# A change to a kernel

A Trainium2 kernel in raw Bass. Each change is traced through the code before it is run; then its result is given, and at the end why.

## The inputs

From the reference program:

~~~python
D_MODEL = 1024
BATCH = 1
SEQ = 256
DEPTH = 1
CHUNK = 64
HGRN_HEADS = 4
HGRN_DK = 128
HGRN_DV = 128
HGRN_WIDTH = HGRN_HEADS * HGRN_DK
HGRN_VWIDTH = HGRN_HEADS * HGRN_DV
HGRN_BLOCK = 16
HGRN_F_MIN = 1e-30
MLA_HEADS = 4
MLA_Q_RANK = 256
MLA_KV_RANK = 128
MLA_NOPE = 128
MLA_ROPE = 64
MLA_V = 128
MLA_QK = MLA_NOPE + MLA_ROPE
ROPE_THETA = 10000.0
Q_BLOCK = 128
MASK_VALUE = -1e30
S5_GROUPS = 32
S5_GROUP_CH = 16
S5_STATE = 64
S5_WIDTH = S5_GROUPS * S5_GROUP_CH
S5_DT_MIN = 0.001
S5_DT_MAX = 0.1
LRU_WIDTH = 512
LRU_BLOCKS = 8
LRU_BLOCK_W = LRU_WIDTH // LRU_BLOCKS
LRU_CONV = 4
LRU_C = 8.0
N_BRANCH = 4
BRANCH_WIDTH = 512
N_EXPERTS = 32
TOP_K = 4
EXPERT_FF = 1024
SWIGLU_ALPHA = 1.702
SWIGLU_LIMIT = 7.0
EXPERT_BLOCK = 256
DEEPNORM_ALPHA = (2.0 * DEPTH) ** 0.25
DEEPNORM_BETA = (8.0 * DEPTH) ** -0.25
LN_EPS = 1e-5
RMS_EPS = 1e-6
D_IN = sum(IN_SPLITS)
IN_OFFSETS = tuple(int(v) for v in np.cumsum(IN_SPLITS)[:-1])
~~~

The reference program's inputs, by name, type and shape:

~~~text
x: float32 [1, 256, 1024]
positions: int32 [1, 256]
w_in: float32 [1, 1024, 8128]
b_gate: float32 [1, 4, 1024]
hgrn_lb_logits: float32 [1, 512]
hgrn_norm_w: float32 [1, 512]
mla_q_norm_w: float32 [1, 256]
mla_wq_b: float32 [1, 256, 768]
mla_kv_norm_w: float32 [1, 128]
mla_wkv_b: float32 [1, 128, 1024]
s5_a_re: float32 [1, 32, 64]
s5_a_im: float32 [1, 32, 64]
s5_log_dt: float32 [1, 32]
s5_b_re: float32 [1, 32, 64, 16]
s5_b_im: float32 [1, 32, 64, 16]
s5_c_re: float32 [1, 32, 16, 64]
s5_c_im: float32 [1, 32, 16, 64]
s5_d: float32 [1, 32, 16]
s5_w_glu: float32 [1, 512, 512]
s5_b_glu: float32 [1, 512]
lru_conv_w: float32 [1, 4, 512]
lru_conv_b: float32 [1, 512]
lru_wa: float32 [1, 8, 64, 64]
lru_ba: float32 [1, 512]
lru_wx: float32 [1, 8, 64, 64]
lru_bx: float32 [1, 512]
lru_a_param: float32 [1, 512]
w_branch: float32 [1, 4, 512, 1024]
w_out: float32 [1, 1024, 1024]
ln1_w: float32 [1, 1024]
ln1_b: float32 [1, 1024]
ln2_w: float32 [1, 1024]
ln2_b: float32 [1, 1024]
router_w: float32 [1, 1024, 32]
router_b: float32 [1, 32]
moe_w1: float32 [1, 32, 1024, 2048]
moe_b1: float32 [1, 32, 2048]
moe_w2: float32 [1, 32, 1024, 1024]
moe_b2: float32 [1, 32, 1024]
~~~

## The kernel

This version passes the check below. Parts that the changes do not touch are left out, as marked.

~~~python
from contextlib import ExitStack
import numpy as np
import concourse.bass as bass
from concourse import mybir
ALU = mybir.AluOpType
ACT = mybir.ActivationFunctionType
F32 = mybir.dt.float32
I32 = mybir.dt.int32
U8 = mybir.dt.uint8
U32 = mybir.dt.uint32
X = mybir.AxisListType.X
P = 128
SEQ = 256
D = 1024
KD = D // P
# ... lines 16 to 47 left out
R1 = 8
# ... lines 49 to 60 left out
def weight_stream():
    s = [("lx", 0), ("lx", 1), ("su", 0), ("su", 1), ("lg", 0), ("lg", 1), ("cq", 0)]
# ... lines 63 to 70 left out
COL = {"lx": LX, "lg": LG, "su": SU, "cq": CQ, "ckv": CKV, "gl": GL, "hf": HF, "hq": HQ, "hi": HI, "hg": HG}
STREAM = weight_stream()
PROJ = [c for c in STREAM if c[0] in COL]
# ... lines 74 to 79 left out
def encoder_layer(nc, A, out, dbg=None):
    with ExitStack() as ctx:
        def sb(name, shape, dt=F32):
            return ctx.enter_context(nc.sbuf_tensor(name, shape, dt))
        def sem(name):
            return ctx.enter_context(nc.semaphore(name))
        banks = ctx.enter_context(nc.psum_tensor("banks", [P, 8, 512], F32))
        bank = [banks[:, i, :] for i in range(8)]
        ring = sb("ring", [P, NSLOT * SLOT])
        merge_gate = ring[:, R1 * SLOT:].rearrange("p (c t) -> p c t", t=SEQ)
        ident = sb("ident", [P, P])
        ones = sb("ones", [P, P])
# ... lines 92 to 103 left out
        acc_xT = sb("acc_xT", [P, 2 * KD, SEQ])
        acc, xT = acc_xT[:, 0:KD, :], acc_xT[:, KD:, :]
# ... lines 106 to 108 left out
        def at(off, *shape):
            n = int(np.prod(shape))
            assert off + n <= ARENA, (off, shape, ARENA)
            v = arena[:, off:off + n]
            if len(shape) == 1:
                return v
            names = "abcd"[:len(shape)]
            return v.rearrange(f"p ({' '.join(names)}) -> p {' '.join(names)}", **dict(zip(names[1:], shape[1:])))
        class At:
            def __init__(self, base):
                self.o = base
            def __call__(self, *shape):
                v = at(self.o, *shape)
                self.o += int(np.prod(shape))
# ... lines 123 to 139 left out
        lx = m(4, SEQ + 4)
# ... lines 141 to 151 left out
        hg_s = m(2, HEADS, P)
        hg_x = m(HEADS, P)
        hg_sq = [m(512), m(512)]
        hg_rs = [m(512), m(512)]
        second = m.o
        m = At(second)
        cq = m(2, SEQ)
        ckv = m(SEQ)
        sq = m(3, SEQ)
        rst = m(2, SEQ)
        qn = m(4, SEQ)
        kn = m(4, SEQ)
        vv = m(2, 512)
        rp1, rp2 = m(2, SEQ), m(2, SEQ)
        tA, tB = m(2, SEQ), m(2, SEQ)
        m_tmp = tA.rearrange("p a b -> p (a b)")
        hg_v, hg_g = m(2, 512), m(4 * SEQ)
        wa = sb("wa", [P, 4, P])
        wx = sb("wx", [P, 4, P])
        cos_p, sin_p = wa[:, 0:2, :].rearrange("p a b -> p (a b)"), wa[:, 2:4, :].rearrange("p a b -> p (a b)")
        ang = wx[:, 0:2, :].rearrange("p a b -> p (a b)")
        ang2 = wx[:, 2:4, :].rearrange("p a b -> p (a b)")
        qm1 = acc[:, 0:4, :]
        qm2 = acc[:, 4:8, :]
        probs = [rst[:, i, :] for i in range(2)]
        probsT = [sq.rearrange("p a b -> p (a b)")[:, i * SEQ:(i + 1) * SEQ].rearrange("p (a b) -> p a b", a=2) for i in range(2)]
        rows = sb("rows", [P, P])
# ... lines 179 to 185 stand in the diff
        y_acc = m(2, D)
        ln_w, ln_b = m(D), m(D)
        b1_all = m(512)
        hT = at(m.o, KD, SEQ)
        xg = m(KD, 2 * CAP)
        cmp_at = m.o
        g1, g2, g3 = m(512), m(512), m(512)
        actT = m(4, P)
        y_pair = m(D)
        wselT = m(2, P)
        sel = m(2, 2 * CAP)
        wsel = m(2, P)
        esel = m(CAP)
        logits = m(2, NE)
        wfull, rank = m(2, NE + 1), m(2, NE + 1)
        member = m(2, NE)
        top = m(2, 8)
        b2_all = m(D)
        cmp = at(cmp_at, NITEM, 96)
        oneh = cmp.rearrange("p a b -> p (a b)")[:, 0:2 * TOPK * NE].rearrange("p (a b) -> p a b", b=NE)
        wTd = m(2, P)
        rb = m(NE)
        rw = m(KD, NE)
        item_off = m(NITEM)
        item_ef = m(NITEM)
        cand = m(3, 96)
        top_i = sb("top_i", [P, 2, 8], U32)
        item_e = sb("item_e", [1, 32], I32)
        x_res = y_acc
        ln2_w, ln2_b = sb("ln2_w", [P, D]), sb("ln2_b", [P, D])
        landed = [sem(f"landed{i}") for i in range(R1)]
# ... lines 217 to 223 stand in the diff
            s_psum smax_ready sexp_ready p_norm pT_psum pT_ready o_psum o_evac lbe_req lbe_ready lv_ready lv_psum lv_used mask_in hs_clear cross_ready
            ho_psum ho_sq hss_psum yA_ready merge_psum merge_used acc_ready xres_in ln_in h_ready
            hT_psum hT_act rw_in logit_psum rs_req rs_ready rb_in b_in topexp_req topexp_ready route_ready rank_psum wT_psum wT_ready esel_ready sel_ready member_ready mix_psum xg_psum xg_ready expert_chunk_used gmin_ready sig_ready act_ready at_psum at_ready ypair_vec ypair_act
            wsel_ready wselT_psum wselT_ready comb_psum comb_used ln2_in out_ready out_sent v_chain f_chain a_chain g_chain items_ready spilled reloaded
            """.split()
        S = {n: sem(n) for n in names}
        def v_(name, i=0, n=1):
            return vec[:, VR[name] + i:VR[name] + i + n]
# ... lines 232 to 238 stand in the diff
            n = int(np.prod(shape))
            v = ring[:, s * SLOT:s * SLOT + n]
            names = "abcd"[:len(shape)]
            return v.rearrange(f"p ({' '.join(names)}) -> p {' '.join(names)}", **dict(zip(names[1:], shape[1:])))
        w_in = A["w_in"].rearrange("(k p) n -> p k n", p=P)
        w1 = A["moe_w1"]
        w2 = A["moe_w2"]
        def chunk_source(c):
            if c[0] in COL:
                lo = COL[c[0]] + CW * c[1]
                w = 192 if c[0] == "ckv" else CW
                return (KD, w), w_in[:, :, lo:lo + w]
            if c[0] == "wglu":
                return (4, 512), A["s5_w_glu"].rearrange("(k p) n -> p k n", p=P)
            if c[0] == "wq":
                return (2, 768), A["mla_wq_b"].rearrange("(k p) n -> p k n", p=P)
            if c[0] == "wkv":
                return (1, 1024), A["mla_wkv_b"].rearrange("(k p) n -> p k n", p=P)
            if c[0] == "wb":
                return (4, 512), A["w_branch"][c[1]].rearrange("(k p) n -> p k n", p=P)[:, :, 512 * c[2]:512 * c[2] + 512]
            return (2, D), A["w_out"][256 * c[1]:256 * c[1] + 256, :].rearrange("(k p) n -> p k n", p=P)
        block = ctx.enter_context(nc.Block())
        def expert_source(e, c):
            if c < NW1:
                return w1[e, 256 * c:256 * c + 256, :].rearrange("(p k) n -> p (k n)", k=2)
            return w2[e, 512 * (c - NW1):512 * (c - NW1) + 512, :].rearrange("(p k) n -> p (k n)", k=4)
        def unit_of(i):
            return ring[:, i * UNIT:(i + 1) * UNIT]
        even_unit = [arena_unit, unit_of(0), unit_of(1)]
        odd_unit = [unit_of(2), unit_of(3), acc_xT.rearrange("p a b -> p (a b)")]
        each_unit = [unit_of(4), unit_of(5), yT[:, :, :, :].rearrange("p a b c -> p (a b c)")]
        def expert_unit(c, odd=0):
            if c >= NFIRST:
                return each_unit[c - NFIRST]
            return odd_unit[c] if odd else even_unit[c]
        def landed_of(c, odd=0):
            if c >= NFIRST:
                return each_landed[c - NFIRST]
            return odd_landed[c] if odd else even_landed[c]
        def landed_count(c, n, odd):
            if c >= NFIRST:
                return (n + 1) * 16
            return (n + 1) * 8 if odd else n * 8 + 16
        @block.sync
# ... lines 283 to 290 stand in the diff
                    sp.wait_ge(S["cross_ready"], 1)
                    load(0, 0, 0)
                if i >= R1:
                    sp.wait_ge(S["chunk_used"], i - R1 + 1)
                shape, src = chunk_source(c)
                sp.dma_start(slot(slot_of[c], *shape), src).then_inc(landed[i % R1], 16)
            sp.wait_ge(S["chunk_used"], used_up("wb", 1, 1))
            load(0, 0, 1)
            sp.wait_ge(S["chunk_used"], used_up("wb", 0, 1))
            load(0, 0, 2)
            sp.wait_ge(S["acc_ready"], 4)
            load(0, 0, 3)
            load(0, 0, 4)
            load(0, 0, 5)
            sp.wait_ge(S["chunk_used"], used_up("wo", 1))
            load(1, 1, 0)
            sp.wait_ge(S["chunk_used"], used_up("wo", 3))
            load(1, 1, 1)
            load(1, 1, 2)
            with sp.Fori(0, NPAIR - 1) as p:
                for odd in range(2):
                    n = p * 2 + odd
                    for c in range(NFIRST):
                        sp.wait_ge(S["expert_chunk_used"], n * NU + c + 1)
                        load(n + 2, odd, c)
                    for c in range(NFIRST, NU):
                        sp.wait_ge(S["expert_chunk_used"], n * NU + c + 1)
                        load(n + 1, 1 - odd, c)
            for c in range(NFIRST, NU):
                sp.wait_ge(S["expert_chunk_used"], (NE - 2) * NU + c + 1)
                load(NE - 1, 1, c)
            sp.wait_ge(S["items_ready"], 1)
            n_items = sp.value_load(item_e[0:1, NITEM:NITEM + 1], min_val=0, max_val=NITEM)
            with sp.If(n_items > 0):
                with sp.Fori(0, n_items) as j:
                    e = sp.value_load(item_e[0:1, bass.ds(j, 1)], min_val=0, max_val=NE - 1)
                    for c in range(NU):
                        sp.wait_ge(S["expert_chunk_used"], (j + NE - 1) * NU + c + 1)
                        load(e, 0, c)
            sp.wait_ge(S["out_ready"], 1)
            sp.dma_start(out[0][0:P, :], y_acc[:, 0, :]).then_inc(S["out_sent"], 16)
            for dh in range(2):
                sp.wait_ge(S["out_ready"], 2 + dh)
                sp.dma_start(out[0][P:2 * P, 512 * dh:512 * dh + 512], y_acc[:, 1, 512 * dh:512 * dh + 512]).then_inc(S["out_sent"], 16)
            sp.wait_ge(S["out_sent"], 48)
        @block.gpsimd
        def _(pool):
            g = [0]
            def link(ins):
# ... lines 340 to 349 stand in the diff
            nc.gpsimd.iota(iota_i[:, :], pattern=[[1, SEQ]], base=0, channel_multiplier=0).then_inc(S["iota_ready"], 1)
            nc.gpsimd.memset(wa[:, :, :], 0.0).then_inc(S["const_ready"], 1)
            nc.gpsimd.memset(wx[:, :, :], 0.0).then_inc(S["const_ready"], 1)
            link(nc.gpsimd.memset(blockmask[:, :], 1.0))
            link(nc.gpsimd.affine_select(out=blockmask[:, :], in_=blockmask[:, :], compare_op=ALU.is_ge, fill=0.0,
                                         base=0, pattern=[[-16, 8]], channel_multiplier=1))
            link(nc.gpsimd.affine_select(out=blockmask[:, :], in_=blockmask[:, :], compare_op=ALU.is_ge, fill=0.0,
                                         base=15, pattern=[[16, 8]], channel_multiplier=-1))
            link(nc.gpsimd.memset(headmask[:, :], 1.0))
            link(nc.gpsimd.affine_select(out=headmask[:, :], in_=headmask[:, :], compare_op=ALU.is_ge, fill=0.0,
                                         base=0, pattern=[[-32, HEADS]], channel_multiplier=1))
            link(nc.gpsimd.affine_select(out=headmask[:, :], in_=headmask[:, :], compare_op=ALU.is_ge, fill=0.0,
                                         base=31, pattern=[[32, HEADS]], channel_multiplier=-1))
            link(nc.gpsimd.memset(earlier[:, :], 1.0))
            nc.gpsimd.affine_select(out=earlier[:, :], in_=earlier[:, :], compare_op=ALU.is_gt, fill=0.0,
                                    base=0, pattern=[[1, P]], channel_multiplier=-1).then_inc(S["const_ready"], 1)
# ... lines 366 to 372 stand in the diff
            def link(ins):
                ac[0] += 1
                ins.then_inc(S["a_chain"], 1)
                act.wait_ge(S["a_chain"], ac[0])
            nvec = 0
            for name, src in (("a_re", "s5_a_re"), ("a_im", "s5_a_im"), ("hnorm", "hgrn_norm_w"), ("qnorm", "mla_q_norm_w"),
                              ("kvnorm", "mla_kv_norm_w"), ("dskip", "s5_d"), ("bglu", "s5_b_glu"), ("convw", "lru_conv_w"),
                              ("convb", "lru_conv_b"), ("ba", "lru_ba"), ("bx", "lru_bx"), ("apar", "lru_a_param"),
                              ("lb", "hgrn_lb_logits"), ("bgate", "b_gate")):
                n = A[src].shape[0]
                act.dma_start(rows[VR[name]:VR[name] + n, :], A[src]).then_inc(S["vec_in"], 16)
                nvec += 1
            assert nvec == 14
            act.dma_start(level_mask[:, :, :], A["level_mask"].rearrange("p (a b) -> p a b", b=P)).then_inc(S["mask_in"], 16)
            act.dma_start(inv_freq[:, :], A["inv_freq"]).then_inc(S["pos_in"], 16)
            act.dma_start(small[0:S5T, 0:2], A["s5_log_dt"]).then_inc(S["dt_in"], 16)
            proj_n = [0]
            def projected(c):
                i = proj_n[0]
                assert PROJ[i] == c, (PROJ[i], c)
                proj_n[0] += 1
                act.wait_ge(S["chunk_used"], STREAM.index(c) + 1)
                return bank[i % 2]
            def evac_gate(n):
                b = projected(("gl", n))
                for j in range(2):
# ... lines 399 to 405 stand in the diff
                    act.dma_start(tile_[p0:p0 + 64, :, p0:p0 + 64], A[src].rearrange("(i h) r c -> h r i c", h=2)[half]).then_inc(S["lru_in"], 16)
            act.dma_start(s_raw[:, 0, :].rearrange("p (a b) -> p a b", a=16), A["s5_b_re"].rearrange("(j q) c -> q j c", q=P)).then_inc(S["s5_in"], 16)
            act.dma_start(s_raw[:, 1, :].rearrange("p (a b) -> p a b", a=16), A["s5_b_im"].rearrange("(j q) c -> q j c", q=P)).then_inc(S["s5_in"], 16)
            act.dma_start(s_raw[:, 2, :].rearrange("p (a b) -> p a b", a=4), A["s5_c_re"].rearrange("(j q) c -> q j c", q=P)).then_inc(S["s5_in"], 16)
            act.dma_start(s_raw[:, 3, :].rearrange("p (a b) -> p a b", a=4), A["s5_c_im"].rearrange("(j q) c -> q j c", q=P)).then_inc(S["s5_in"], 16)
            act.wait_ge(S["iota_read"], 1)
            act.dma_start(pos_i[:, :], A["positions"].to_broadcast([P, SEQ])).then_inc(S["pos_in"], 16)
            for i in range(2):
                b = projected(("lx", i))
                nc.scalar.activation(lx[:, 2 * i:2 * i + 2, 3:3 + SEQ], b[:, :].rearrange("p (a b) -> p a b", a=2), ACT.Copy)\
                    .then_inc(S["proj_evac"], 1)
            act.wait_ge(S["dt_exp"], 1)
            nc.scalar.activation(small[:, 32:48], small[:, 16:32], ACT.Exp).then_inc(S["s5_small"], 1)
            act.wait_ge(S["s5_mag"], 1)
            nc.scalar.activation(small[:, 80:96], small[:, 48:64], ACT.Exp).then_inc(S["s5_small"], 1)
            act.wait_ge(S["absa_ready"], 1)
            nc.scalar.activation(small[:, 364:368], small[:, 360:364], ACT.Exp, scale=-1.0).then_inc(S["expa_ready"], 1)
            act.wait_ge(S["lbe_req"], 1)
            nc.scalar.activation(small[:, 404:408], small[:, 400:404], ACT.Exp).then_inc(S["lbe_ready"], 1)
            act.wait_ge(S["s5_theta"], 1)
            nc.scalar.activation(small[:, 112:144], small[:, 144:176], ACT.Sin).then_inc(S["s5_trig0"], 1)
            for i in range(2):
                b = projected(("su", i))
                nc.scalar.activation(su[:, 2 * i:2 * i + 2, :].rearrange("p a b -> p (a b)"), b[:, :], ACT.Copy).then_inc(S["proj_evac"], 1)
            for i in range(4):
                act.wait_ge(S["gate_psum"], i + 1)
                nc.scalar.activation(lr_r[:, i, :], bank[3 + i][:, 0:SEQ], ACT.Sigmoid, bias=v_("ba", i)).then_inc(S["gate_act"], 1)
# ... lines 433 to 452 left out
            for i in range(4):
                nc.scalar.activation(lr_t[:, i, :], lr_r[:, i, :], ACT.Tanh, scale=small[:, 380 + i:381 + i]).then_inc(S["lru_exp"], 1)
                nc.scalar.activation(lx[:, i, 0:SEQ], lr_r[:, i, :], ACT.Exp, scale=small[:, 384 + i:385 + i]).then_inc(S["lru_exp"], 1)
# ... lines 456 to 465 left out
            act.dma_start(ln2_w[:, :], A["ln2_w"].to_broadcast([P, D])).then_inc(S["ln2_in"], 16)
            act.dma_start(ln2_b[:, :], A["ln2_b"].to_broadcast([P, D])).then_inc(S["ln2_in"], 16)
# ... lines 468 to 481 left out
            for i in range(4):
                if i == 0:
                    act.wait_ge(S["glu_psum"], 1)
                if i == 2:
                    act.wait_ge(S["chunk_used"], STREAM.index(("wglu", 0)) + 1)
# ... lines 487 to 491 left out
            for n in range(6):
                if n < 5:
                    act.wait_ge(S["mla_psum"], n + 1)
                else:
                    act.wait_ge(S["chunk_used"], STREAM.index(("wkv", 0)) + 1)
# ... lines 497 to 539 left out
            act.dma_start(x_res, A["x"][0].rearrange("(h p) n -> p h n", p=P)).then_inc(S["xres_in"], 16)
            act.dma_start(ln_w, A["ln1_w"].to_broadcast([P, D])).then_inc(S["ln_in"], 16)
            act.dma_start(ln_b, A["ln1_b"].to_broadcast([P, D])).then_inc(S["ln_in"], 16)
            act.dma_start(rb, A["router_b"].to_broadcast([P, NE])).then_inc(S["rb_in"], 16)
            act.dma_start(rw.rearrange("p (c k) n -> p c (k n)", k=2), A["router_w"].rearrange("(c p k) n -> p c (k n)", p=P, k=2)).then_inc(S["rw_in"], 16)
            for g in range(4):
                act.dma_start(b1_all[NE * g:NE * g + NE, :], A["moe_b1"][:, 512 * g:512 * g + 512]).then_inc(S["b_in"], 16)
            act.dma_start(b2_all[0:NE, :], A["moe_b2"]).then_inc(S["b_in"], 16)
# ... lines 548 to 593 left out
        def _(pe):
            mm = nc.tensor.matmul
            st = [0]
            pj = [0]
            def chunk(c):
                i = st[0]
                assert STREAM[i] == c, (STREAM[i], c)
                st[0] += 1
                pe.wait_ge(landed[i % R1], need[c])
                shape, _ = chunk_source(c)
                return slot(slot_of[c], *shape)
            open_slot = [None]
            def proj(c, parts=(0, 1)):
                if parts[0] == 0:
                    open_slot[0] = chunk(c)
                    pj[0] += 1
                w = open_slot[0]
                i = pj[0] - 1
                if i >= 2 and parts[0] == 0:
                    pe.wait_ge(S["proj_evac"], i - 1)
                b = bank[i % 2]
                for j in parts:
                    if c[0] == "hi":
                        for k in range(KD):
                            last = mm(b[:, j * CW:j * CW + CW], xT[:, k, j * P:j * P + P], w[:, k, :], start=k == 0, stop=k == KD - 1)
                    elif c[0] == "ckv" and j == 0:
                        for k in range(KD):
                            last = mm(b[:, 0:SEQ], w[:, k, 0:P], xT[:, k, :], start=k == 0, stop=k == KD - 1)
                    elif c[0] == "ckv":
                        pe.wait_ge(S["bu_free"], 8)
                        for half in range(2):
                            for k in range(KD):
                                for h in range(HEADS):
                                    last = mm(bank[3 + half][32 * h:32 * h + 32, SEQ:], w[:, k, P + R2 * half:P + R2 * half + R2], xT[:, k, :],
                                              start=k == 0, stop=k == KD - 1)
                    else:
                        for k in range(KD):
                            last = mm(b[:, j * SEQ:(j + 1) * SEQ], w[:, k, j * P:j * P + P], xT[:, k, :], start=k == 0, stop=k == KD - 1)
                if parts[-1] == 1:
                    last.then_inc(S["chunk_used"], 1)
            def merge(br, j, u):
                if j % 2 == 0:
                    open_slot[0] = chunk(("wb", br, j // 2))
                w = open_slot[0]
                if u >= 2:
                    pe.wait_ge(S["merge_used"], u - 1)
                for i in range(2):
                    for k in range(4):
# ... lines 642 to 657 stand in the diff
            nc.tensor.transpose(bank[7][:, P:P + S5T], small[0:S5T, 64:192], ident[0:S5T, 0:S5T]).then_inc(S["vec_psum"], 1)
            proj(("lx", 1))
            proj(("su", 0))
            proj(("su", 1))
            pe.wait_ge(S["lru_in"], 16 * 4)
            for i in range(4):
                pe.wait_ge(S["xc_ready"], i + 1)
                mm(bank[3 + i][:, 0:SEQ], wa[:, i, :], xc[:, i, :], start=True, stop=True)
                mm(bank[3 + i][:, SEQ:], wx[:, i, :], xc[:, i, :], start=True, stop=True).then_inc(S["gate_psum"], 1)
            proj(("lg", 0))
            proj(("lg", 1))
            proj(("cq", 0))
            pe.wait_ge(S["exp_ready"], 1)
            pe.wait_ge(S["gate_act"], 8)
            for i in range(4):
                for q in range(4):
                    src = b_exp[:, i, 4 * q:4 * q + 4, :].rearrange("p a b -> p (a b)") if i < 2 else c_exp[:, i - 2, q, :]
                    last = nc.tensor.transpose(bank[3 + i][:, q * P:q * P + P], src, ident[:, :])
                last.then_inc(S["prep_psum"], 1)
            pe.wait_ge(S["prep_evac"], 4)
            pe.wait_ge(S["proj_evac"], 4)
            def drive(h):
                if h >= 2:
                    pe.wait_ge(S["bu_free"], h - 1)
                for i in range(2):
                    for j in (2 * h, 2 * h + 1):
                        q, r = j // 4, 32 * (j % 4)
# ... lines 685 to 698 left out
            for h in range(8):
                proj(("gl", 2 * h))
                if h < 7:
                    drive(h + 1)
                proj(("gl", 2 * h + 1))
                if h:
                    read_out(h - 1)
            proj(("ckv", 0))
            read_out(7)
            proj(("hf", 0))
# ... lines 709 to 719 left out
            last.then_inc(S["chunk_used"], 1)
# ... lines 721 to 733 left out
            last.then_inc(S["chunk_used"], 1)
# ... lines 735 to 742 left out
            for half in range(2):
                pe.wait_ge(S["mla_evac"], 2 + half)
                mm(bank[7 - 2 * half][:, :].rearrange("p (a b) -> p a b", a=HEADS), ckv[:, half * P:half * P + P], wv, start=True, stop=True)\
                    .then_inc(S["chunk_used"] if half else S["mla_psum"], 1)
            for c in (("hf", 1), ("hq", 0), ("hq", 1)):
                proj(c)
# ... lines 749 to 767 left out
            for n in range(8 + 2):
# ... lines 769 to 777 left out
                if 1 <= n <= 8:
# ... lines 779 to 782 left out
                    for kt in range(i % 2 + 1):
                        last = nc.tensor.transpose(bank[5][:, kt * P:kt * P + P], probs[i % 2][:, kt * P:kt * P + P], ident[:, :])
# ... lines 785 to 795 left out
                if n < len(filler):
                    c, part = filler[n]
                    proj(c, (part,))
# ... lines 799 to 833 left out
            for half in range(2):
                for k in range(KD):
                    if half == 0 and k % 2 == 0:
                        pe.wait_ge(S["acc_ready"], k // 2 + 1)
                    for dh in range(2):
                        last = mm(bank[MIX_BANK[half][dh]][:, :], acc[:, k, half * P:half * P + P], wo[k // 2][:, k % 2, 512 * dh:512 * dh + 512],
                                  start=k == 0, stop=k == KD - 1)
                    if half and k % 2:
                        last.then_inc(S["chunk_used"], 1)
# ... lines 843 to 851 left out
            for half in range(2):
# ... lines 853 to 856 left out
                for k in range(KD):
                    last = nc.tensor.transpose(bank[HT_BANK[half][k // 4]][:, (k % 4) * P:(k % 4 + 1) * P], h_tok[:, half, k * P:k * P + P], ident[:, :])
                    if k % 4 == 3:
                        last.then_inc(S["hT_psum"], 1)
                for k in range(KD):
                    if k % 4 == 0:
                        pe.wait_ge(S["hT_act"], 2 * half + 1 + k // 4)
                    last = mm(bank[4][:, half * NE:half * NE + NE], hT[:, k, half * P:half * P + P], rw[:, k, :], start=k == 0, stop=k == KD - 1)
            last.then_inc(S["logit_psum"], 1)
            def gather(g, cols=2 * CAP):
                pe.wait_ge(S["sel_ready"], g + 1)
                for k in range(KD):
# ... lines 869 to 875 left out
            mm(bank[4][:, NE:2 * NE], ones[:, :], member[:, 0, :], start=False, stop=True)
            mm(bank[4][:, 2 * NE:3 * NE], ones[:, :], member[:, 0, :], start=True, stop=False)
            mm(bank[4][:, 2 * NE:3 * NE], ones[:, :], member[:, 1, :], start=False, stop=True).then_inc(S["rank_psum"], 1)
            pe.wait_ge(S["route_ready"], 1)
            for half in range(2):
                last = nc.tensor.transpose(bank[6][0:NE, half * P:half * P + P], wfull[:, half, 0:NE], ident[:, :])
# ... lines 882 to 898 left out
            def second_layer(n, odd, bias_next=None, last_pair=False):
                pe.wait_ge(S["act_ready"], n + 1)
                for j in range(4):
                    last = nc.tensor.transpose(bank[5][:, j * P:j * P + P], g1[:, j * P:j * P + P], ident[:, :])
# ... lines 903 to 919 left out
            def weights(m_, rows_=P):
# ... lines 921 to 923 left out
                for half in range(2):
                    last = nc.tensor.transpose(bank[7][0:rows_, half * P:half * P + P], wsel[:, half, 0:rows_], ident[:, :])
                last.then_inc(S["wselT_psum"], 1)
            def add_sum(alone=False):
                for i in range(4):
                    half, dh = i // 2, i % 2
                    last = mm(bank[COMB_BANK[i]][:, :], ident[:, :], y_acc[:, half, 512 * dh:512 * dh + 512], start=True, stop=alone)
# ... lines 931 to 974 left out
                pe.wait_ge(S["comb_used"], n_items * 4 + (NPAIR + 1) * 4)
                add_sum(alone=True)
        @block.vector
        def _(dve):
            V = nc.vector
            vc = [0]
            base = [0]
            tail = [False]
            fc = [0]
            def link(ins):
                if tail[0]:
                    fc[0] += 1
                    ins.then_inc(S["f_chain"], 1)
                    dve.wait_ge(S["f_chain"], fc[0])
                    return
                vc[0] += 1
                ins.then_inc(S["v_chain"], 1)
                dve.wait_ge(S["v_chain"], base[0] + vc[0])
            def inverse_root(dst, src, eps, nth):
                link(V.tensor_scalar(dst, src, eps, None, ALU.add))
                V.reciprocal(dst, dst).then_inc(S["rs_req"], 1)
                dve.wait_ge(S["rs_ready"], nth)
            def sm(lo, n=16):
                return small[:, lo:lo + n]
            dve.wait_ge(S["iota_ready"], 1)
            V.tensor_copy(iota[:, :], iota_i[:, :]).then_inc(S["iota_read"], 1)
            dve.wait_ge(S["iota_read"], 1)
# ... lines 1002 to 1010 stand in the diff
            link(V.tensor_copy(sm(16), bank[7][:, P:P + S5T]))
            V.tensor_copy(vec[:, :], bank[7][:, 0:NVEC]).then_inc(S["vec_ready"], 1)
            dve.wait_ge(S["vec_ready"], 1)
            V.tensor_copy(small[:, 500:501], small[:, 16:17]).then_inc(S["dt_exp"], 1)
            V.scalar_tensor_tensor(sm(360, 4), v_("apar", 0, 4), -1.0, v_("apar", 0, 4), ALU.mult, ALU.max).then_inc(S["absa_ready"], 1)
            V.tensor_tensor(sm(400, 4), v_("lb", 0, 4), v_("lb", 0, 4), ALU.subtract).then_inc(S["lbe_req"], 1)
            dve.wait_ge(S["s5_small"], 1)
            link(V.tensor_tensor(sm(48), v_("a_re", 0, 16), sm(32), ALU.mult))
            link(V.tensor_tensor(sm(64), v_("a_im", 0, 16), sm(32), ALU.mult))
            V.tensor_copy(small[:, 501:502], small[:, 48:49]).then_inc(S["s5_mag"], 1)
            link(V.tensor_scalar(sm(96), sm(64), INV2PI, MAGIC, ALU.mult, ALU.add))
            link(V.tensor_scalar(sm(96), sm(96), MAGIC, None, ALU.subtract))
            for c in (C1, C2, C3):
                link(V.scalar_tensor_tensor(sm(64), sm(96), -c, sm(64), ALU.mult, ALU.add))
            link(V.tensor_scalar(sm(176), sm(64), INV2PI, None, ALU.mult))
            link(V.tensor_scalar(sm(144), sm(64), PI_LOW, -PI_LOW, ALU.min, ALU.max))
            link(V.scalar_tensor_tensor(sm(160), sm(144), -1.0, sm(144), ALU.mult, ALU.min))
            V.tensor_scalar(sm(160), sm(160), float(np.pi / 2), None, ALU.add).then_inc(S["s5_theta"], 1)
            dve.wait_ge(S["expa_ready"], 1)
            z, s_, s2, po = sm(364, 4), sm(368, 4), sm(372, 4), sm(388, 4)
            link(V.tensor_scalar(s_, z, 2.0, None, ALU.add))
            link(V.reciprocal(s_, s_))
            link(V.tensor_tensor(s_, s_, z, ALU.mult))
            link(V.tensor_tensor(s2, s_, s_, ALU.mult))
            link(V.tensor_scalar(po, s2, 1.0 / 17, 1.0 / 15, ALU.mult, ALU.add))
            for d_ in (13, 11, 9, 7, 5, 3, 1):
# ... lines 1037 to 1050 left out
            for i in range(4):
                link(V.tensor_scalar(xc[:, i, :], lx[:, i, 3:3 + SEQ], v_("convw", 12 + i), v_("convb", i), ALU.mult, ALU.add))
                for tap in range(3):
                    ins = V.scalar_tensor_tensor(xc[:, i, :], lx[:, i, tap:tap + SEQ], v_("convw", 4 * tap + i), xc[:, i, :], ALU.mult, ALU.add)
# ... lines 1055 to 1078 left out
            dve.wait_ge(S["s5_in"], 64)
# ... lines 1080 to 1084 left out
            for i, (ca, cb, op) in enumerate(((cr, ci, ALU.subtract), (ci, cr, ALU.add))):
# ... lines 1086 to 1117 left out
            link(V.scalar_tensor_tensor(lr_t, lx[:, :, 0:SEQ], 1.0, lr_t, ALU.add, ALU.mult))
# ... lines 1119 to 1170 left out
            dve.wait_ge(S["pos_in"], 32)
# ... lines 1172 to 1196 left out
            dve.wait_ge(S["chunk_used"], STREAM.index(("wq", 0)) + 1)
# ... lines 1198 to 1230 left out
            def merge(br, j):
# ... lines 1232 to 1235 left out
                else:
                    dve.wait_ge(S["chunk_used"], STREAM.index(("wb", br, j // 2)) + 1)
                gate = merge_gate[:, 8 * br + 2 * j:8 * br + 2 * j + 2, :].rearrange(flat)
                dst = acc[:, 2 * j:2 * j + 2, :].rearrange(flat)
# ... lines 1240 to 1306 left out
            link(V.tensor_reduce(expert_mask[:, :], ident[:, :].rearrange("p (g e) -> p e g", g=4), X, ALU.add))
            V.tensor_scalar(esel, ones[:, 0:CAP], expert_mask[:, 0:1], None, ALU.mult).then_inc(S["esel_ready"], 1)
# ... lines 1309 to 1312 left out
            def norm(half, dst, src, nth):
                st_ = small[:, 300:312].rearrange("p (a b) -> p a b", a=2)
                for dh in range(2):
                    link(V.bn_stats(st_[:, dh, :], src[:, half, 512 * dh:512 * dh + 512]))
# ... lines 1317 to 1319 left out
                link(V.scalar_tensor_tensor(src[:, half, :], src[:, half, :], small[:, 312:313], ln_w, ALU.subtract, ALU.mult))
                dve.wait_ge(S["rs_ready"], nth)
                for k in range(2):
                    ins = V.scalar_tensor_tensor(rows_apart(dst[:, half, :], k), every_second(src[:, half, :], k), small[:, 314:315], every_second(ln_b, k), ALU.mult, ALU.add)
# ... lines 1324 to 1326 left out
            for half in range(2):
                if half:
                    dve.wait_ge(S["chunk_used"], len(STREAM))
# ... lines 1330 to 1365 left out
            def bias_row(e):
                V.tensor_scalar(esel, ones[:, 0:CAP], expert_mask[:, bass.ds(e, 1)], None, ALU.mult).then_inc(S["esel_ready"], 1)
# ... lines 1368 to 1390 left out
            link(V.tensor_tensor_scan(cand[:, 1, :], ones[:, 0:96], cand[:, 0, :], 0.0, ALU.mult, ALU.add))
# ... lines 1392 to 1418 left out
            def combine(m_, first=False):
                for i in range(4):
# ... lines 1421 to 1423 left out
                    if first:
# ... lines 1425 to 1431 left out
            combine(0, first=True)
# ... lines 1433 to 1465 left out
                    swiglu(j + NE, 0)
                    second_out(j + NE, 0)
                    dve.wait_ge(S["comb_used"], j * 4 + (NPAIR + 1) * 4)
                    combine(j + NPAIR + 1)
                    dve.wait_ge(S["comb_used"], j * 4 + (NPAIR + 2) * 4)
                dve.wait_ge(S["reloaded"], 1)
            assert vc[0] - before == 4, vc[0] - before
            dve.wait_ge(S["ln2_in"], 32)
            tail[0] = True
            for half in range(2):
                st_ = small[:, 300:312].rearrange("p (a b) -> p a b", a=2)
                total = banks[:, COMB_BANK[2 * half]:COMB_BANK[2 * half] + 2, :]
                y = y_acc[:, half, :].rearrange("p (a b) -> p a b", a=2)
                for dh in range(2):
                    dve.wait_ge(S["comb_psum"], NPAIR * 4 + 2 * half + dh + 1)
                    link(V.bn_stats(st_[:, dh, :], total[:, dh, :]))
                link(V.bn_aggr(small[:, 312:314], st_))
                link(V.tensor_scalar(small[:, 314:315], small[:, 313:314], LN_EPS, None, ALU.add))
                V.reciprocal(small[:, 314:315], small[:, 314:315]).then_inc(S["rs_req"], 1)
                link(V.scalar_tensor_tensor(y, total, small[:, 312:313], ln2_w[:, :].rearrange("p (a b) -> p a b", a=2), ALU.subtract, ALU.mult))
                dve.wait_ge(S["rs_ready"], 6 + half)
                if half == 0:
                    V.scalar_tensor_tensor(y_acc[:, 0, :], y_acc[:, 0, :], small[:, 314:315], ln2_b[:, :], ALU.mult, ALU.add).then_inc(S["out_ready"], 1)
                    dve.wait_ge(S["out_ready"], 1)
                else:
                    for dh in range(2):
                        piece = slice(512 * dh, 512 * dh + 512)
# ... lines 1493 to 1499 stand in the diff
    "lru_conv_w": (16, 128), "lru_conv_b": (4, 128), "lru_wa": (8, 64, 64), "lru_ba": (4, 128), "lru_wx": (8, 64, 64), "lru_bx": (4, 128),
    "lru_a_param": (4, 128), "w_branch": (4, 512, 1024), "w_out": (1024, 1024), "ln1_w": (1, 1024), "ln1_b": (1, 1024),
    "ln2_w": (1, 1024), "ln2_b": (1, 1024), "router_w": (1024, 32), "router_b": (1, 32),
    "moe_w1": (32, 1024, 2048), "moe_b1": (32, 2048), "moe_w2": (32, 1024, 1024), "moe_b2": (32, 1024),
}
def kernel(**inputs):
    import numpy as _np
    import concourse.bacc as _bacc
    from concourse import mybir as _mybir
    from concourse.bass_utils import run_bass_kernel_spmd as _run
# ... lines 1510 to 1516 stand in the diff
    freq = _np.float32(10000.0) ** (-_np.arange(0, ROPE, 2, dtype=_np.float32) / _np.float32(ROPE))
    arrays["in_inv_freq"] = _np.ascontiguousarray(_np.tile(freq, HEADS).reshape(P, 1).astype(_np.float32))
    s_, t_ = _np.meshgrid(_np.arange(P), _np.arange(P), indexing="ij")
    masks = [s_ == t_] + [(s_ // (2 * b) == t_ // (2 * b)) & (s_ // b < t_ // b) for b in LEVELS[1:]]
    arrays["in_level_mask"] = _np.ascontiguousarray(_np.concatenate(masks, axis=1).astype(_np.uint8))
    for name, a in arrays.items():
        aps[name[3:]] = nc.dram_tensor(name, a.shape, _mybir.dt.from_np(a.dtype), kind="ExternalInput").ap()
    out = nc.dram_tensor("out", (1, SEQ, D), F32, kind="ExternalOutput").ap()
    encoder_layer(nc, aps, out)
    r = _run(nc, [arrays], core_ids=[0])
    return r.results[0]["out"]
~~~

## The check

Each version is built for the chip and then run in the instruction-level simulator with its race detector on. The run must end, and the outputs must be finite and agree with the reference within bounds. A version can fail by a data race, a semaphore race, a deadlock, NaN or inf, wrong values, a read of memory that it has not written, or a refusal by the build. The simulator fills memory that was never written with NaN and refuses most reads of bytes that still belong to an earlier tile.

## Change 1, to the kernel above

~~~diff
--- before.py
+++ after.py
@@ -179,7 +179,6 @@
         level_mask = sb("level_mask", [P, len(LEVELS), P], U8)
         inv_freq = sb("inv_freq", [P, 1])
         pos_i = iota_i
-        x_tok = acc[:, :, :].rearrange("p (h k) t -> p h (k t)", h=2)
         m = At(0)
         arena_unit = m(UNIT)
         h_tok = m(2, D)
@@ -217,7 +216,7 @@
         even_landed = [sem(f"even_landed{i}") for i in range(NFIRST)]
         odd_landed = [sem(f"odd_landed{i}") for i in range(NFIRST)]
         each_landed = [sem(f"each_landed{i}") for i in range(NFIRST, NU)]
-        names = """chunk_used const_ready iota_ready iota_read x_in vec_in dt_in s5_in lru_in pos_in xT_psum xT_vec vec_psum vec_ready
+        names = """chunk_used const_ready iota_ready iota_read vec_in dt_in s5_in lru_in pos_in ones_ready vec_psum vec_ready
             dt_rows dt_exp s5_small s5_mag s5_theta s5_trig0 exp_ready prep_psum prep_evac f_ready trig_ready bu_psum bu_free x_ready x_used
             y_evac gelu_ready glu_psum glu_gate yC_ready proj_evac xc_ready gate_psum gate_act absa_ready expa_ready sp_ready
             lru_exp lru_b2 lru_sqrt yD_ready cos_req cos_ready sq_ready ss_psum norm_ready mla_psum mla_evac mla_masked
@@ -232,7 +231,9 @@
         turn = R1 // 2 - (len(STREAM) - 4)
         slot_of = {c: (i + turn) % R1 for i, c in enumerate(STREAM)}
         assert [slot_of[("wo", i)] for i in range(4)] == [4, 5, 6, 7]
-        need = {c: 16 * (i // R1 + 1) for i, c in enumerate(STREAM)}
+        pieces = 4
+        first_in = [sem(f"first_in{i}") for i in range(pieces)]
+        need = {c: 16 * (i // R1 + (0 if i % R1 == 0 else 1)) for i, c in enumerate(STREAM)}
         def used_up(*c):
             return STREAM.index(c) + 1
         def slot(s, *shape):
@@ -283,8 +284,16 @@
         def _(sp):
             def load(e, odd, c):
                 sp.dma_start(expert_unit(c, odd), expert_source(e, c)).then_inc(landed_of(c, odd), 16)
-            sp.dma_start(x_tok, A["x"][0].rearrange("(h p) n -> p h n", p=P)).then_inc(S["x_in"], 16)
+            x_rows = A["xT"].rearrange("(k p) t -> p k t", p=P)
+            shape, src = chunk_source(STREAM[0])
+            first = slot(slot_of[STREAM[0]], *shape)
+            for i in range(pieces):
+                ks = slice(KD // pieces * i, KD // pieces * (i + 1))
+                sp.dma_start(xT[:, ks, :], x_rows[:, ks, :]).then_inc(first_in[i], 16)
+                sp.dma_start(first[:, ks, :], src[:, ks, :]).then_inc(first_in[i], 16)
             for i, c in enumerate(STREAM):
+                if i == 0:
+                    continue
                 if i == 2:
                     sp.wait_ge(S["vec_in"], 16 * 14)
                 if c == ("wo", 0):
@@ -340,10 +349,10 @@
                 g[0] += 1
                 ins.then_inc(S["g_chain"], 1)
                 pool.wait_ge(S["g_chain"], g[0])
+            nc.gpsimd.memset(ones[:, :], 1.0).then_inc(S["ones_ready"], 1)
             link(nc.gpsimd.memset(ident[:, :], 0.0))
             link(nc.gpsimd.affine_select(out=ident[:, :], in_=ident[:, :], compare_op=ALU.not_equal, fill=1.0,
                                          base=0, pattern=[[-1, P]], channel_multiplier=1))
-            nc.gpsimd.memset(ones[:, :], 1.0).then_inc(S["const_ready"], 1)
             nc.gpsimd.memset(ones_128[:, :], 1.0 / 128).then_inc(S["const_ready"], 1)
             nc.gpsimd.memset(ones_256[:, :], 1.0 / 256).then_inc(S["const_ready"], 1)
             nc.gpsimd.memset(half_pi[:, :], float(np.pi / 2)).then_inc(S["const_ready"], 1)
@@ -366,7 +375,7 @@
             pool.wait_ge(S["x_used"], 8)
             pool.wait_ge(S["x_ready"], 8)
             nc.gpsimd.memset(hg_s, 0.0).then_inc(S["hs_clear"], 1)
-        NCONST = 7
+        NCONST = 6
         @block.scalar
         def _(act):
             ac = [0]
@@ -399,7 +408,7 @@
                     ins = nc.scalar.activation(merge_gate[:, 2 * n + j, :], b[:, j * SEQ:(j + 1) * SEQ], ACT.Sigmoid,
                                                bias=v_("bgate", 2 * n + j))
                 ins.then_inc(S["proj_evac"], 1)
-            act.wait_ge(S["const_ready"], 6)
+            act.wait_ge(S["const_ready"], 5)
             for half in range(2):
                 p0 = 64 * half
                 for tile_, src in ((wa, "lru_wa"), (wx, "lru_wx")):
@@ -642,16 +651,19 @@
                         c = 2 * (j % 2) + i
                         last = mm(bank[3 + u % 2][:, i * SEQ:(i + 1) * SEQ], w[:, k, c * P:(c + 1) * P], yT[:, br, k, :], start=k == 0, stop=k == 3)
                 last.then_inc(S["merge_psum"] if j % 2 == 0 else S["chunk_used"], 1)
+            pe.wait_ge(S["ones_ready"], 1)
+            for i in range(6):
+                mm(bank[6][:, 0:P], ones[:, :], ones[:, :], start=True, stop=True)
+            w = slot(slot_of[STREAM[0]], *chunk_source(STREAM[0])[0])
+            st[0] += 1
+            pj[0] += 1
+            for j in range(2):
+                for k in range(KD):
+                    if j == 0 and k % (KD // pieces) == 0:
+                        pe.wait_ge(first_in[k // (KD // pieces)], 32)
+                    last = mm(bank[0][:, j * SEQ:(j + 1) * SEQ], w[:, k, j * P:j * P + P], xT[:, k, :], start=k == 0, stop=k == KD - 1)
+            last.then_inc(S["chunk_used"], 1)
             pe.wait_ge(S["const_ready"], NCONST)
-            pe.wait_ge(S["x_in"], 16)
-            for r in range(4):
-                for kk in range(2):
-                    for half in range(2):
-                        k = 2 * r + kk
-                        last = nc.tensor.transpose(bank[3 + r][:, kk * SEQ + half * P:kk * SEQ + half * P + P], x_tok[:, half, k * P:k * P + P], ident[:, :])
-                last.then_inc(S["xT_psum"], 1)
-            pe.wait_ge(S["xT_vec"], 4)
-            proj(("lx", 0))
             pe.wait_ge(S["vec_in"], 16 * 14)
             nc.tensor.transpose(bank[7][:, 0:NVEC], rows[0:NVEC, :], ident[0:NVEC, 0:NVEC])
             pe.wait_ge(S["dt_rows"], 1)
@@ -1002,9 +1014,6 @@
             dve.wait_ge(S["const_ready"], NCONST)
             link(V.memset(lx[:, :, 0:3], 0.0))
             link(V.memset(b_exp, 0.0))
-            for r in range(4):
-                dve.wait_ge(S["xT_psum"], r + 1)
-                V.tensor_copy(xT[:, 2 * r:2 * r + 2, :].rearrange("p a b -> p (a b)"), bank[3 + r][:, :]).then_inc(S["xT_vec"], 1)
             dve.wait_ge(S["dt_in"], 16)
             V.tensor_copy(small[0:S5T, 64:192].rearrange("p (a b) -> p a b", a=2), small[0:S5T, 0:2].unsqueeze(2).to_broadcast([S5T, 2, 64])).then_inc(S["dt_rows"], 1)
             dve.wait_ge(S["vec_psum"], 1)
@@ -1493,7 +1502,7 @@
                         V.scalar_tensor_tensor(y_acc[:, 1, piece], y_acc[:, 1, piece], small[:, 314:315], ln2_b[:, piece], ALU.mult, ALU.add)\
                             .then_inc(S["out_ready"], 1)
 SHAPES = {
-    "x": None, "positions": None, "w_in": (1024, 8128), "b_gate": (32, 128), "hgrn_lb_logits": (4, 128), "hgrn_norm_w": (4, 128),
+    "x": None, "xT": None, "positions": None, "w_in": (1024, 8128), "b_gate": (32, 128), "hgrn_lb_logits": (4, 128), "hgrn_norm_w": (4, 128),
     "mla_q_norm_w": (2, 128), "mla_wq_b": (256, 768), "mla_kv_norm_w": (1, 128), "mla_wkv_b": (128, 1024),
     "s5_a_re": (16, 128), "s5_a_im": (16, 128), "s5_log_dt": (16, 2), "s5_b_re": (2048, 16), "s5_b_im": (2048, 16),
     "s5_c_re": (512, 64), "s5_c_im": (512, 64), "s5_d": (4, 128), "s5_w_glu": (512, 512), "s5_b_glu": (4, 128),
@@ -1510,7 +1519,7 @@
     nc = _bacc.Bacc("TRN2", target_bir_lowering=False, num_devices=1, dynamic_dma_scratch_size=1024)
     arrays, aps = {}, {}
     for name, shape in SHAPES.items():
-        a = _np.ascontiguousarray(inputs[name])
+        a = _np.ascontiguousarray(inputs["x"][0].T if name == "xT" else inputs[name])
         if shape is not None:
             a = a.reshape(shape)
         arrays["in_" + name] = a
~~~

### Trace

1. Hunks in order.
 - `x_tok`, a view of `acc`, is dropped.
 - Names: `x_in`, `xT_psum`, `xT_vec` go and `ones_ready` comes.
 - `pieces = 4`, four semaphores `first_in`, and a new `need` formula over `landed`.
 - SP: the x load becomes four pairs of DMAs into `xT` and the first ring slot, and stream item 0 is skipped.
 - Pool: the `ones` memset moves to the front and signals `ones_ready`.
 - `NCONST` goes 7 to 6, and the scalar wait goes 6 to 5.
 - PE: six matmuls on `ones` into bank 6, the first projection written out into bank 0, and the transposes into banks 3 to 6 removed.
 - Vector: four copies from banks 3 to 6 into `xT` removed.
 - Host: `"xT": None`, made from `inputs["x"][0].T`.

2. Layout of `xT`. The host array is (1024, 256), and `"(k p) t -> p k t"` puts x[t, 128k+p] at `xT[p, k, t]`. The old code transposed `x_tok[:, half, k*P:k*P+P]`, tokens on partitions, into columns `kk*SEQ + half*P`, then copied to `xT[:, 2r:2r+2]`. For r=1, kk=1, half=1, k=3, this gives features 384..511 and tokens 128..255 at `xT[:, 3, 128:256]`. Both layouts agree. `A["x"][0].rearrange("(h p) n ...")` shows that x has three dims, so `[0].T` is the right matrix. With shape None there is no reshape, and `name[3:]` of "in_xT" is "xT", the key that SP uses.

3. The split. `KD // pieces` is 2, so the slices are 0:2, 2:4, 4:6, 6:8 and cover k=0..7. The weight piece is `src[:, ks, :]`, [128, 2, 256], into `first[:, ks, :]` of the same shape. The last dim is contiguous on both sides of each DMA, there are at most a few hundred runs, and dim 0 carries the partitions. The operands are legal.

4. Can PE read before a piece lands? Each `first_in[i]` gets 16 from the xT piece and 16 from the weight piece, and PE waits `first_in[k // 2], 32` at k=0,2,4,6 of j=0. The Trainium skill (DMA page) warns that two DMAs sharing a semaphore can fill each other's count. That bites for a partial wait. Here 32 is the full sum, reachable only when both have finished. The j=1 pass re-reads the same k after all four waits. Closed.

5. `landed` counts. Item 0 no longer touches `landed[0]`. Item 8 is the first to add 16 there, and `need` for i=8 is 16*(1+0)=16. For i=16 it is 32 after the second add. For i=1, 16*(0+1)=16; i=9 gives 32. Item 0's `need` is 0, and `chunk` is never called for it. Reuse of the slot: SP at i=8 waits `chunk_used >= 1`, which the last matmul of the written-out projection increments. PE has by then waited on all four pieces, so both the earlier writes and the reads are ordered before the reload.

6. PE bookkeeping. `st[0]` becomes 1, so `chunk(("lx", 1))` finds STREAM[1]. `pj[0]` becomes 1, so lx 1 has i=1 and bank 1; su 0 has i=2, waits `proj_evac >= 1`, and takes bank 0. Scalar's `projected(("lx", 0))` waits `chunk_used >= 1` and reads bank 0, which is where the new loop writes. `open_slot` is set again by the next `proj`. Each bank 0 region of 256 columns opens and closes its group before the next opens, so the `start` clearing of the whole bank's bits does no harm: data of j=0 stay and nothing accumulates on them later.

7. Warm-up matmuls. Do they read written bytes? `ones` is memset by Pool with `ones_ready`, and PE waits 1 on it. The operands are fp32 [128,128] from SBUF, and the output is 128 columns in one bank. All six start and stop, and no engine reads the result. Bank 6's printed next writer is PE again, in order. TensorE matmuls complete in program order by the skill's TensorE page. The old vector read of bank 6 (r=3) is gone with its waits. No collision shows.

8. `const_ready`. Remaining increments in Pool order: ones_128, ones_256, half_pi, wa, wx, earlier: 6 = `NCONST`. Scalar needs wa and wx before its DMAs into them; these are the fourth and fifth, so 5 is right. All increments come from one FIFO queue, and each core does its share in order, so the fifth count names wx's completion.

9. Who reads `ones` without `ones_ready`? The vector engine uses it in `esel` and the scan. Before those it waits `vec_psum`, which PE raises after its own wait on `ones_ready`. So an ordered chain exists through PE. Uses in left-out vector lines after `vec_psum` have it too. `ident` is linked in Pool before the const increments, and PE still waits `NCONST` before the first transpose with it.

10. Orders lost with `xT_vec`. Formerly PE's first projection, and so scalar's lx evacuation, came after the vector memsets of `lx[:, :, 0:3]` and `b_exp`. Now nothing orders `V.memset(lx[:, :, 0:3], 0.0)` with the first scalar write (i=0) of `lx[:, 2i:2i+2, 3:3+SEQ]`; `iota_read` precedes the memset. Do they overlap? Rows are 260 long; the memset takes elements 0..2 and scalar takes 3..258. They are disjoint bytes, interleaved by row. No shared memory, so no race, unless accesses are compared by outer bounds, which the check's words do not say. The pad is read by the vector engine after its own link. `b_exp` and `lx` are both live when the memset runs; their placement is left out. The `su` evacuation follows `s5_theta`, a vector signal after both memsets.

11. Is `xT` or the slot used by anyone before the DMAs? The DMAs start at once. The slot was already loaded at once before. `xT` was formerly written only after the transposes; the printed views `qm1` and `qm2` lie in `acc`, not `xT`. The later overwrite through `odd_unit[2]` waits `used_up("wo", 3)`, after all projections. Dropping the x load into `acc` removes a writer only; `x_res` is loaded separately into `y_acc`.

12. Deadlock. PE's first part waits only on Pool's first instruction and on SP's eight DMAs, which wait on nothing. Scalar waits for `iota_read` from vector, which waits on `iota_ready` from Pool. Vector then waits `const_ready` 6, and `vec_psum` from PE, which needs `vec_in`, `dt_rows`. `dt_rows` needs `dt_in` from a scalar DMA issued without these waits. No cycle. Semaphores change by +2 net (3 gone, 5 new); the listed names stay under the 256 on the core, of which some are reserved. SBUF does not grow.

13. Weighing. Layout, counts and slot reuse close. The riskiest new access is the unordered pair on `lx`, closed by columns 0:3 against 3:3+SEQ; next is the first projection's read of the pieces, closed by `pe.wait_ge(first_in[...], 32)`. A remaining doubt is a left-out use of a dropped name. The forecast is that the version passes.

Verdict before the run: it passes the check (chance of passing: 88 in 100).

### Result

The version passed the check. It also gave the right result on a Trainium2 chip.

## Why change 1 passed

A near version failed with a semaphore race:

~~~text
SemaphoreRace: PE (I-808) waits for semaphore $121 x_in >= 16, which can be met by SP (I-52) (incremented it to 16) and also by SP (I-56) (incremented it to 48): on hardware the wait may pass after either.
~~~

From that version to this one:

~~~diff
--- before.py
+++ after.py
@@ -217,5 +217,5 @@
         odd_landed = [sem(f"odd_landed{i}") for i in range(NFIRST)]
         each_landed = [sem(f"each_landed{i}") for i in range(NFIRST, NU)]
-        names = """chunk_used const_ready iota_ready iota_read x_in vec_in dt_in s5_in lru_in pos_in ones_ready vec_psum vec_ready
+        names = """chunk_used const_ready iota_ready iota_read vec_in dt_in s5_in lru_in pos_in ones_ready vec_psum vec_ready
             dt_rows dt_exp s5_small s5_mag s5_theta s5_trig0 exp_ready prep_psum prep_evac f_ready trig_ready bu_psum bu_free x_ready x_used
             y_evac gelu_ready glu_psum glu_gate yC_ready proj_evac xc_ready gate_psum gate_act absa_ready expa_ready sp_ready
@@ -233,5 +233,6 @@
         assert [slot_of[("wo", i)] for i in range(4)] == [4, 5, 6, 7]
         pieces = 4
-        need = {c: 16 * (i // R1 + (pieces if i % R1 == 0 else 1)) for i, c in enumerate(STREAM)}
+        first_in = [sem(f"first_in{i}") for i in range(pieces)]
+        need = {c: 16 * (i // R1 + (0 if i % R1 == 0 else 1)) for i, c in enumerate(STREAM)}
         def used_up(*c):
             return STREAM.index(c) + 1
@@ -289,6 +290,6 @@
             for i in range(pieces):
                 ks = slice(KD // pieces * i, KD // pieces * (i + 1))
-                sp.dma_start(xT[:, ks, :], x_rows[:, ks, :]).then_inc(S["x_in"], 16)
-                sp.dma_start(first[:, ks, :], src[:, ks, :]).then_inc(landed[0], 16)
+                sp.dma_start(xT[:, ks, :], x_rows[:, ks, :]).then_inc(first_in[i], 16)
+                sp.dma_start(first[:, ks, :], src[:, ks, :]).then_inc(first_in[i], 16)
             for i, c in enumerate(STREAM):
                 if i == 0:
@@ -660,6 +661,5 @@
                 for k in range(KD):
                     if j == 0 and k % (KD // pieces) == 0:
-                        pe.wait_ge(S["x_in"], 16 * (k // (KD // pieces) + 1))
-                        pe.wait_ge(landed[0], 16 * (k // (KD // pieces) + 1))
+                        pe.wait_ge(first_in[k // (KD // pieces)], 32)
                     last = mm(bank[0][:, j * SEQ:(j + 1) * SEQ], w[:, k, j * P:j * P + P], xT[:, k, :], start=k == 0, stop=k == KD - 1)
             last.then_inc(S["chunk_used"], 1)
~~~

The split start was most likely to break where PE decides which pieces have landed. SP starts eight DMAs with no wait between them. The near version put all four `xT` pieces on `x_in` and all four weight pieces on `landed[0]`, and PE waited 16, 32, 48, 64 in turn. The message shows the fault on the first wait: `x_in >= 16` can be met by I-52, which brought it to 16, or by I-56, which brought it to 48. I-56 is likely a later `xT` piece, so the wait does not prove that piece 0 is in. The weight waits on `landed[0]` had the same form; the message does not name them.

The passing version gives pair i its own `first_in[i]` and waits `pe.wait_ge(first_in[k // (KD // pieces)], 32)`. Only two DMAs add to that semaphore, 16 each, so 32 is the full total and means both have landed, in either order. `need` then counts only whole-chunk loads on `landed[0]`: 16 for item 8, which SP issues after `chunk_used >= 1`.

The deciding rule is in the Trainium skill's DMA page, and the message agrees: DMAs from one queue need not complete in issue order, and a partial count over several in flight names none of them.

The trace in hindsight. Step 4 decided it: 32 is the full sum of the two DMAs on `first_in[i]`, and a shared semaphore bites only on a partial wait. Step 5 recounts correctly: `need` is 16 for item 8, 32 for items 9 and 16. Step 8's 6 and 5, step 10's columns 0..2 against 3..258, and step 12's three names gone and five new also hold.

The pass settles, for the checker, step 10's doubt over interleaved but disjoint accesses to `lx`, and step 13's doubt over a left-out use of a dropped name. Step 10 left the placement of `b_exp` and `lx` open because those lines are not printed; step 9's remark on left-out vector lines rests on their order after `vec_psum`.

To carry over. When one load is split into several DMAs in flight, check that every wait asks for the full total of all DMAs on its semaphore, save those ordered after the wait or after the DMAs that it counts. A staged wait over DMAs that no such order separates needs its own semaphore per stage, and the expected counts of later loads must be recomputed.
